# A change to a kernel

A Trainium2 kernel in Tile for eight cores. Each change is traced through the code before it is run; then its result is given, and at the end why.

## The inputs

From the reference program:

~~~python
D_MODEL = 1024
BATCH = 1
SEQ = 512
DEPTH = 2
CHUNK = 64
N_META = 16
Q_BLOCK = 128
PAD = Q_BLOCK - N_META
N_A_LAYERS = DEPTH // 2
N_B_LAYERS = DEPTH - N_A_LAYERS
RMS_EPS = 1e-6
GN_EPS = 1e-5
ROPE_THETA = 10000.0
MASK_VALUE = -1e30
RET_HEADS = 4
RET_QK_DIM = D_MODEL // RET_HEADS
RET_V_DIM = 2 * D_MODEL // RET_HEADS
RET_IN = 2 * RET_HEADS * RET_QK_DIM + 2 * RET_HEADS * RET_V_DIM
MLA_HEADS = 8
MLA_NOPE = 128
MLA_ROPE = 64
MLA_V = 128
MLA_Q_RANK = 768
MLA_KV_RANK = 512
FFN_HIDDEN = ((8 * D_MODEL + 3 * 256 - 1) // (3 * 256)) * 256
kernel_name = "yoco_retention_mla_meta_chunk_causal_trunk"
_drawn_inputs = setup_float32
def setup_float32(seed: int = 0) -> dict:
    key = jax.random.key(0)
    ks = jax.random.split(key, 24)
    f32 = jnp.float32
    res = (2 * DEPTH) ** -0.5
    def w(k, shape, fan_in, scale=1.0):
        return jax.random.normal(k, shape, f32) * (fan_in ** -0.5) * scale
    def gain(k, shape):
        return 1.0 + 0.02 * jax.random.normal(k, shape, f32)
    return {
        "x": jax.random.normal(ks[0], (BATCH, SEQ, D_MODEL), f32),
        "meta": jax.random.normal(ks[1], (N_META, D_MODEL), f32),
        "norm_mix_g": gain(ks[2], (DEPTH, D_MODEL)),
        "norm_ffn_g": gain(ks[3], (DEPTH, D_MODEL)),
        "ret_w_in": w(ks[4], (N_A_LAYERS, D_MODEL, RET_IN), D_MODEL),
        "ret_gn_g": gain(ks[5], (N_A_LAYERS, RET_HEADS * RET_V_DIM)),
        "ret_w_o": w(ks[6], (N_A_LAYERS, RET_HEADS * RET_V_DIM, D_MODEL), RET_HEADS * RET_V_DIM, res),
        "mla_norm_kv_g": gain(ks[7], (D_MODEL,)),
        "mla_w_kv_a": w(ks[8], (D_MODEL, MLA_KV_RANK + MLA_ROPE), D_MODEL),
        "mla_kv_a_norm_g": gain(ks[9], (MLA_KV_RANK,)),
        "mla_w_kv_b": w(ks[10], (MLA_KV_RANK, MLA_HEADS * (MLA_NOPE + MLA_V)), MLA_KV_RANK),
        "mla_w_q_a": w(ks[11], (N_B_LAYERS, D_MODEL, MLA_Q_RANK), D_MODEL),
        "mla_q_a_norm_g": gain(ks[12], (N_B_LAYERS, MLA_Q_RANK)),
        "mla_w_q_b": w(ks[13], (N_B_LAYERS, MLA_Q_RANK, MLA_HEADS * (MLA_NOPE + MLA_ROPE)), MLA_Q_RANK),
        "mla_w_o": w(ks[14], (N_B_LAYERS, MLA_HEADS * MLA_V, D_MODEL), MLA_HEADS * MLA_V, res),
        "ffn_w1": w(ks[15], (DEPTH, D_MODEL, FFN_HIDDEN), D_MODEL),
        "ffn_w3": w(ks[16], (DEPTH, D_MODEL, FFN_HIDDEN), D_MODEL),
        "ffn_w2": w(ks[17], (DEPTH, FFN_HIDDEN, D_MODEL), FFN_HIDDEN, res),
        "final_g": gain(ks[18], (D_MODEL,)),
    }
def setup_float32(seed=0):
    import zlib
    import numpy as np
    out = dict(_drawn_inputs(seed))
    spreads = {}
    factors = {'norm_mix_g': 4.311,
     'norm_ffn_g': 5.255,
     'ret_gn_g': 8.0,
     'mla_norm_kv_g': 8.0,
     'mla_kv_a_norm_g': 8.0,
     'mla_q_a_norm_g': 8.0,
     'final_g': 2.907}
    for name, (base, spread) in spreads.items():
        noise = np.random.default_rng([zlib.crc32(name.encode()), seed]).standard_normal(out[name].shape)
        drawn = base * np.exp(spread * noise) if base else spread * noise
        out[name] = __import__('jax').numpy.asarray(drawn.astype(out[name].dtype))
    for name, factor in factors.items():
        out[name] = (out[name] * factor).astype(out[name].dtype)
    return out
def setup_inputs():
    return {k: jnp.asarray(v).astype(jnp.bfloat16) for k, v in setup_float32(0).items()}
~~~

## The kernel

This version passes the check below. Parts that the changes do not touch are left out, as marked.

~~~python
import math
from contextlib import ExitStack
import numpy as np
import concourse.bass as bass
from concourse import mybir
from concourse.replica_groups import get_cc_xor_peer_info
G8 = [list(range(8))]
ALL = ("core_a", "core_b", "hbm")
F32 = mybir.dt.float32
F16 = mybir.dt.float16
BF = mybir.dt.bfloat16
I32 = mybir.dt.int32
AF = mybir.ActivationFunctionType
ALU = mybir.AluOpType
AX = mybir.AxisListType
SYNC = mybir.DependencyInfo(mybir.DependencyClass.Sync, mybir.DependencyReason.DATA)
def input_shard_spec():
    return {
        "ffn_w1": (None, None, ALL),
        "ffn_w3": (None, None, ALL),
        "ffn_w2": (None, ALL, None),
        "mla_w_kv_b": (None, ALL),
        "mla_w_q_b": (None, None, ALL),
        "mla_w_o": (None, ALL, None),
        "ret_gn_g": (None, ALL),
        "ret_w_o": (None, ALL, None),
    }
def _tables():
    def rope(dim):
        inv = (1.0 / (np.float32(10000.0) ** (np.arange(0, dim, 2, dtype=np.float32) / np.float32(dim)))).astype(np.float32)
        ang = np.arange(528, dtype=np.float32)[:, None] * inv[None, :]
        return np.cos(ang).astype(np.float32).T, np.sin(ang).astype(np.float32).T
    cr, sr = rope(256)
    ordr = np.concatenate([16 + np.arange(256), np.arange(16), 16 + 256 + np.arange(256)])
    ret_cs = np.stack([cr[:, ordr], sr[:, ordr]], 1).astype(np.float16)
    cm, sm = rope(64)
    c2 = np.concatenate([cm, cm], 0)
    s2 = np.concatenate([-sm, sm], 0)
    mla_x = np.concatenate([c2, s2], 0)[:, 16:].astype(np.float32)
    own = np.zeros((8, 128, 66), np.float32)
    full = np.concatenate([c2, s2], 0)
    for r in range(8):
        cols = np.concatenate([16 + 32 * r + np.arange(32), 2 * r + np.arange(2), 16 + 256 + 32 * r + np.arange(32)])
        own[r] = full[:, cols]
    dec = np.zeros((8, 128, 512), np.float32)
    decm = np.zeros((8, 16, 528), np.float32)
    for r in range(8):
        lg = math.log1p(-2.0 ** (-5.0 - (r // 2)))
        j = np.arange(128)[:, None]
        i = np.arange(512)[None, :]
        dec[r] = np.exp(lg * np.abs(i - j)) * ((i // 64) >= (j // 64)) / 16.0
        decm[r] = np.exp(lg * np.abs(ordr[None, :] - np.arange(16)[:, None])) / 16.0
    return ret_cs, mla_x, own, dec, decm
def kernel(tc, ins, outs):
    nc = tc.nc
    out = outs[0]
    t_ret, t_mla, t_own, t_dec, t_decm = [
        nc.inline_tensor(a, name=n) for a, n in zip(_tables(), ["t_ret", "t_mla", "t_own", "t_dec", "t_decm"])
    ]
    t_id = nc.inline_tensor(np.eye(128, dtype=np.float16), name="t_id")
    with ExitStack() as stack:
        sb = stack.enter_context(tc.sbuf_pool(name="sb", bufs=1))
        wk = stack.enter_context(tc.sbuf_pool(name="wk", bufs=1))
        pm = stack.enter_context(tc.psum_pool(name="pm", bufs=6))
        pt = stack.enter_context(tc.psum_pool(name="pt", bufs=2))
        ET = mybir.EngineType
        stack.enter_context(tc.manual_schedule(engines={ET.PE, ET.DVE, ET.Activation, ET.Pool, ET.SP}))
        def T(shape, dt, name):
            return sb.tile(shape, dt, name=name)
        def W(shape, dt, tag, bufs=1):
            return wk.tile(shape, dt, name=tag, tag=tag, bufs=bufs)
        clk = {"pe": 0.0, "dve": 0.0, "act": 0.0, "pool": 0.0, "dma": 0.0}
        recs, touched, avail, ring = {}, {}, {}, {"mm": [], "tp": []}
        def span(ap):
            name, off, pat = ap.tensor.name, ap.offset, ap.ap
            if not isinstance(off, int):
                return name, 0, 1 << 30
            es = 4 if ap.dtype in (F32, I32) else 2
            lo = off % pat[0][0] if pat[0][0] else off
            return name, lo * es, (lo + sum((c - 1) * st for st, c in pat[1:]) + 1) * es
        def ready(ap):
            name, lo, hi = span(ap)
            return max([t for a, b, t in recs.get(name, ()) if a < hi and b > lo], default=0.0)
        def wrote(ap, t):
            name, lo, hi = span(ap)
            recs[name] = [x for x in recs.get(name, ()) if x[0] < lo or x[1] > hi] + [(lo, hi, t)]
            touched[name] = max(touched.get(name, 0.0), t)
        def is_ap(x):
            return hasattr(x, "ap") and hasattr(x, "tensor")
        def issue(eng, out_, ins_, cost, lat):
            t = max([clk[eng], avail.get(out_.tensor.name, 0.0)] + [ready(a) for a in ins_]) + cost
            clk[eng] = t
            for a in ins_:
                touched[a.tensor.name] = max(touched.get(a.tensor.name, 0.0), t)
            wrote(out_, t + lat)
            return t
        class Queue:
            def __init__(self, eng, obj):
                self.eng, self.obj = eng, obj
            def __getattr__(self, nm):
                f = getattr(self.obj, nm)
                if nm in ("partition_id", "dma_start"):
                    return f
                def call(*args, **kw):
                    aps = [x for x in args if is_ap(x)] + [x for k, x in kw.items() if is_ap(x) and k not in ("out", "accum_out")]
                    out_ = kw["out"] if "out" in kw else aps.pop(0)
                    cols = max([1] + [math.prod(x.shape[1:]) for x in aps + [out_]])
                    slow = any(x.dtype == F32 for x in aps)
                    if self.eng == "act":
                        c = 60 + 0.83 * cols + (80 if is_ap(kw.get("scale")) else 0)
                    elif self.eng == "dve":
                        c = 65 + cols * (1.04 if slow else 0.52)
                    else:
                        c = 330 + cols * (160 if kw.get("op") == ALU.pow else 1.3)
                    t = issue(self.eng, out_, aps, c, 130.0)
                    if kw.get("accum_out") is not None:
                        wrote(kw["accum_out"], t + 130.0)
                    return f(*args, **kw)
                return call
        V, S, G = Queue("dve", nc.vector), Queue("act", nc.scalar), Queue("pool", nc.gpsimd)
        def psum_tile(pool, shape, dt, tag, bufs):
            t = pool.tile(shape, dt, tag=tag, name=tag)
            nm = t[:].tensor.name
            ring[tag].append(nm)
            if len(ring[tag]) > bufs:
                avail[nm] = touched.get(ring[tag][-1 - bufs], 0.0)
            return t
        def mm_ps(dt=F32):
            return psum_tile(pm, [128, 512 if dt == F32 else 1024], dt, "mm", 6)
        def tp_ps(dt=F16):
            return psum_tile(pt, [128, 1024], dt, "tp", 2)
        turn = {"a": 0}
        def pick(cols):
            turn["a"] = 1 - turn["a"]
            return "a" if turn["a"] else "d"
        def evict(out_, in_, cols=256):
            if pick(cols) == "a":
                S.copy(out_, in_)
            else:
                V.tensor_copy(out=out_, in_=in_)
        def evict_scaled(out_, in_, scale, cols=256):
            if pick(cols) == "a":
                S.activation(out_, in_, AF.Copy, scale=scale)
            else:
                V.tensor_scalar(out=out_, in0=in_, scalar1=scale, scalar2=None, op0=ALU.mult)
        last_mm = [None]
        def matmul(out_, lhsT, rhs, start, stop):
            cols = 1
            for c in out_.shape[1:]:
                cols *= c
            issue("pe", out_, [lhsT, rhs], max(28.0, cols / 1.95) * (4 if lhsT.dtype == F32 else 1), 200.0)
            last_mm[0] = nc.tensor.matmul(out_, lhsT=lhsT, rhs=rhs, start=start, stop=stop)
        def transpose(out_, in_, ident):
            issue("pe", out_, [in_, ident], max(30.0, out_.shape[-1] / 1.95) * (2 if in_.dtype == F32 else 1), 200.0)
            last_mm[0] = nc.tensor.transpose(out_, in_, ident)
        wz = T([128, 512], BF, "wz")
        V.memset(wz[:], 0.0)
        def warm(n, cols=512):
            ps = mm_ps()
            clk["pe"] = max(clk["pe"], avail.get(ps[:].tensor.name, 0.0))
            for _ in range(n):
                nc.tensor.matmul(ps[:, 0:cols], lhsT=wz[:, 0:128], rhs=wz[:, 0:cols], start=True, stop=True)
        pending = []
        dma_at = [0.0]
        ffw = []
        done = set()
        def load(o_, i_, ns):
            d = nc.sync.dma_start(out=o_, in_=i_)
            if last_mm[0] is not None:
                tc.add_manual_dep(d.ins, last_mm[0].ins.name, SYNC, reason="load pacing")
            clk["dma"] = max(clk["dma"], clk["pe"] + 1300) + ns
            wrote(o_, clk["dma"] + 900)
        def pump(now):
            if not pending and len(ffw) == 1 and {"ffn00", "ffn01"} <= done:
                ffw.append(load_ffn(1))
            while pending and now >= dma_at[0] and (pending[0][3] is None or pending[0][3] in done):
                o_, i_, ns, _ = pending.pop(0)
                load(o_, i_, ns)
                dma_at[0] = max(dma_at[0], now) + (1.15 if now < 45000 else 2.5) * ns
        def flush():
            while pending:
                load(*pending.pop(0)[0:3])
        class Wait:
            def __init__(self, hi=False, cond=None, stage=False, on=()):
                self.hi, self.cond, self.stage, self.on = hi, cond, stage, [a if is_ap(a) else a[:] for a in on]
        GO = Wait()
        def drive(gens):
            st = [{"g": g, "w": GO, "stage": 0, "i": i} for i, g in enumerate(gens)]
            while st:
                ok = [s for s in st if s["w"].cond is None or s["w"].cond()]
                for s in ok:
                    s["t"] = max([ready(a) for a in s["w"].on], default=0.0)
                now = clk["pe"]
                rd = [s for s in ok if s["t"] <= now + 60]
                if not rd:
                    gap = min(s["t"] for s in ok) - now
                    if gap > 300 and len(st) == 2:
                        warm(int(gap * 0.5 / 262) + 1)
                    clk["pe"] = now + gap
                    pump(now + gap)
                    continue
                s = min(rd, key=lambda s: (not s["w"].hi, s["t"] if s["w"].hi else 0, s["stage"], s["i"]))
                try:
                    s["w"] = next(s["g"])
# ... lines 205 to 207 left out
                s["stage"] += s["w"].stage
                print("CAL", s["i"], s["stage"], int(now), int(clk["pe"]), int(clk["dve"]), int(clk["act"]), int(clk["dma"]), int(s.get("t",0)), last_mm[0].ins.name)
                pump(clk["pe"])
        NO = [34, 32]
        ya = [T([128, 8, 1024], BF, "ya%d" % h) for h in range(2)]
        flat = [t[:].rearrange("p a c -> p (a c)") for t in ya]
        gat = [T([128, 8, 10 * n], F16, "gat%d" % n) for n in NO]
        xb = [T([128, 128 * n], F16, "xb%d" % n) for n in NO]
        hg = [[xb[h][:, 32 * n * c : 32 * n * c + 32 * n] for c in range(2)] for h, n in enumerate(NO)]
        a2a = [[xb[h][:, 32 * n * c : 32 * n * c + 32 * n] for c in range(2, 4)] for h, n in enumerate(NO)]
        rg = [T([128, 8, 3 * n], F32, "rg%d" % n) for n in NO]
        st_all = [T([128, 8, 6], F32, "sta0"), T([128, 8, 4], F32, "sta1")]
# ... lines 220 to 223 left out
        def sent(out_ap, ins_, nbytes):
            t = issue("pool", out_ap, ins_, 60.0, 0.0)
            clk["dma"] = max(clk["dma"], t + 500) + max(50.0, nbytes / 362.0)
            wrote(out_ap, clk["dma"] + 450)
        def exchange(out_ap, in_ap, **kw):
            s = cc.sems[slot[0]]
            slot[0] += 1
            es = 4 if in_ap.dtype == F32 else 2
            sent(out_ap, [in_ap], math.prod(in_ap.shape) * es * (8 if "repeat" in kw else 1))
            inc = cc.remote_dma_broadcast_einops(out_ap, in_ap, remote_sem=s, **kw)
            cc.wait_inc(s, inc, acquire=[out_ap])
        def pair_swap(buf):
            s = cc.sems[slot[0]]
            slot[0] += 1
            sent(buf[:], [buf[:]], 128 * 2 * buf.shape[2])
            for arm in tc.SwitchCoreId([ET.Pool], n=128):
                peer = get_cc_xor_peer_info(arm.logical, 1, node_id_4=arm.node_id_4)
                mine = buf[:, arm.logical % 2, :]
                cc.remote_dma(mine, mine, remote_sem=s, pid=peer.peer_pid, routing_id=peer.peer_routing_id, dma_engine_mask=peer.peer_dma_mask)
            cc.wait_inc(s, 16, acquire=[buf[:]])
        dma = nc.sync.dma_start
        x = ins["x"][0]
        xt = [W([128, 1024], BF, "src%d%d" % (i // 2, i % 2)) for i in range(4)]
        xm = T([16, 1024], BF, "xm")
        idh = T([128, 128], F16, "idh")
        GR = {}
        g_all = T([62, 128], BF, "g_all")
        row = 0
        gsrc = []
        for nm, ap, n in [
            ("mix", ins["norm_mix_g"].rearrange("l (a b) -> (l a) b", b=128), 16),
            ("gn", ins["ret_gn_g"][0].rearrange("(a b) -> a b", b=128), 2),
# ... lines 256 to 260 left out
        ]:
            GR[nm] = (row, n)
            gsrc.append((g_all[row : row + n, :], ap))
            row += n
        ng = row
        for nm in ("mix", "ffn"):
            a0 = GR[nm][0]
            GR[nm + "0"], GR[nm + "1"] = (a0, 8), (a0 + 8, 8)
        g_mix0 = T([8, 128], BF, "g_mix0")
        nc.gpsimd.dma_start(out=g_mix0[:], in_=ins["norm_mix_g"][0].rearrange("(a b) -> a b", b=128))
        S.dma_start(out=idh[:], in_=t_id[:, :])
        dma(out=xt[0][:], in_=x[0:128, :])
        S.dma_start(out=xm[:], in_=ins["meta"][:, :])
        dma(out=xt[1][:], in_=x[128:256, :])
        pid = nc.sync.partition_id()
        hd = pid // 2
        w_in = ins["ret_w_in"][0]
        def W_load(name, ap, kt, cols, step=8):
            step = min(step, kt)
            t = T([128, kt, cols], BF, name)
            v = ap.rearrange("(k p) c -> p k c", p=128)
            for k in range(0, kt, step):
                dma(out=t[:, k : k + step, :], in_=v[:, k : k + step, :])
            return t
        wqk = W_load("wqk", w_in[:, bass.ds((pid % 2) * 1024 + hd * 256, 256)], 8, 256, 4)
        dma(out=xt[2][:], in_=x[256:384, :])
        dma(out=xt[3][:], in_=x[384:512, :])
        rcs = T([128, 2, 528], F16, "rcs")
        dma(out=rcs[:], in_=t_ret[:, :, :])
        wv = W_load("wv", w_in[:, bass.ds(pid * 256 + 2048, 256)], 8, 256)
        dec = T([128, 512], F32, "dec")
        dma(out=dec[:], in_=t_dec[bass.ds(pid, 1), :, :].rearrange("o p c -> (o p) c"))
        decm = T([16, 528], F32, "decm")
        dma(out=decm[:], in_=t_decm[bass.ds(pid, 1), :, :].rearrange("o p c -> (o p) c"))
# ... lines 295 to 299 left out
        dma(out=xo[0:32, :], in_=x[bass.ds(pid * 32, 32), :])
        dma(out=xo[32:34, :], in_=ins["meta"][bass.ds(pid * 2, 2), :])
        dma(out=xo[34:66, :], in_=x[bass.ds(pid * 32 + 256, 32), :])
        own_cs = T([128, 66], F32, "own_cs")
        dma(out=own_cs[:], in_=t_own[bass.ds(pid, 1), :, :].rearrange("o p c -> (o p) c"))
        def later(out_, in_, nbytes, need=None):
            pending.append((out_, in_, nbytes / 330.0, need))
        def later_w(name, ap, kt, cols, alloc=None, step=2, pool=sb, at=None):
            if at is None:
                t = pool.tile([128, kt, alloc or cols], BF, name=name)
            else:
                t = flat[at[0]][:, at[1] : at[1] + kt * (alloc or cols)].rearrange("p (k c) -> p k c", k=kt)
            v = ap.rearrange("(k p) c -> p k c", p=128)
            for k in range(0, kt, step):
                later(t[:, k : k + step, 0:cols], v[:, k : k + step, :], 256.0 * step * cols)
            return t
        def load_ffn(l):
            a = later_w("w1", ins["ffn_w1"][l], 8, 352, step=2, pool=wk)
            b = later_w("w3", ins["ffn_w3"][l], 8, 352, step=2, pool=wk)
            c = W([128, 3, 1024], BF, "w2")
            for k in range(2):
                later(c[:, k, :], ins["ffn_w2"][l, 128 * k : 128 * k + 128, :], 262144.0)
            later(c[0:96, 2, :], ins["ffn_w2"][l, 256:352, :], 196608.0)
            return a, b, c
# ... lines 324 to 329 left out
        wkvb = later_w("wkvb", ins["mla_w_kv_b"], 4, 256, step=4, at=(0, 6144))
# ... lines 331 to 339 left out
        ones_f = T([128, 128], F32, "ones_f")
# ... lines 341 to 356 left out
        V.tensor_copy(out=idb[:], in_=idh[:])
        V.tensor_copy(out=idf[:], in_=idh[:])
        gT = T([128, 64], F32, "gT")
        gT0 = T([128, 8], F32, "gT0")
        def g_of(nm):
            a, n = GR[nm]
            return gT[:, a : a + n]
# ... lines 364 to 378 left out
        def bc_mid(ap2, k):
            return ap2.unsqueeze(1).to_broadcast([128, k, ap2.shape[1]])
        def bc_last(ap2, n):
            return ap2.unsqueeze(2).to_broadcast([128, ap2.shape[1], n])
        NT = [272, 256]
        coff = [0, 272]
        A2A_NS, A2A_GAP, STAT_NS = 1900.0, 900.0, 2000.0
        def tok_tiles(half):
            return [(0, 128), (1, 128), (4, 16)] if half == 0 else [(2, 128), (3, 128)]
        def tcol(i):
            return 256 if i == 4 else 128 * (i % 2)
        hT = [T([128, 8, 34], F32, "hT0"), T([128, 8, 32], F32, "hT1")]
# ... lines 391 to 395 left out
        KT = T([128, 528], F16, "KT")
        KR = T([64, 528], F16, "KR")
        VV = T([128, 5, 128], F16, "VV")
# ... lines 399 to 401 left out
        def col_sums(ps, o, sq):
            kt, n = sq.shape[1], sq.shape[2]
            for k in range(kt):
                matmul(ps[:, o : o + n], ones_b[:], sq[:, k, :], k == 0, k == kt - 1)
        def mean_rstd(half, sq, dim):
            n = sq.shape[2]
            v = W([128, n], F32, "ms%d" % half)
            ps = mm_ps()
            col_sums(ps, 0, sq)
            V.tensor_scalar(out=v[:], in0=ps[:, 0:n], scalar1=1.0 / dim, scalar2=1e-6, op0=ALU.mult, op1=ALU.add)
            return newton_rsqrt(v[:], n, "%d" % half)
        def pre_gain(dst, h, g):
            V.tensor_tensor(out=dst, in0=h, in1=bc_last(g, h.shape[2]), op=ALU.mult)
        def view8(t, w):
            if len(t.shape) == 3:
                t = t[:].rearrange("p r c -> p (r c)")
            return t[:, 0 : 8 * w].rearrange("p (r c) -> p r c", r=8)
# ... lines 419 to 435 left out
        def apply(dst, t, rstd):
            V.tensor_tensor(out=dst, in0=t[:], in1=bc_mid(rstd, t.shape[1]), op=ALU.mult)
        def out_proj(half, n, nk, lhs, rhs):
            N = 8 * n
# ... lines 440 to 463 left out
        def norm_gather(half, n, gname, red):
            g = g_of(gname)
            X = []
            def consume(c, h, cs):
                hn = W([128, 4, n], F16, "hn%d%d" % (half, c))
                pre_gain(hn[:], h, g[:, cs])
                def send():
                    dst = view8(hg[half][c], 4 * n)
                    exchange(dst, hn[:].rearrange("p d t -> p (d t)"), repeat="R p f -> S p R f")
                    X.append(dst.rearrange("p r (d t) -> p r d t", t=n))
                return hn, send
# ... lines 475 to 483 left out
        def prep(half, fill=()):
# ... lines 485 to 498 left out
        def x_square(half, ti, eng):
            i, p = tok_tiles(half)[ti]
            src = xm[:] if i == 4 else xt[i][:]
            s = ss[half][0:p, ti : ti + 1]
            if eng == "a":
                S.activation(junk_a[0:p, :], src, AF.Square, accum_out=s)
            else:
                V.scalar_tensor_tensor(out=junk_d[0:p, :], in0=src, scalar=1.0, in1=src, op0=ALU.mult, op1=ALU.mult, accum_out=s)
        def x_rstd(half):
            tiles = tok_tiles(half)
            nt = len(tiles)
            s = ss[half]
            V.tensor_scalar(out=s[:], in0=s[:], scalar1=1.0 / 1024, scalar2=1e-6, op0=ALU.mult, op1=ALU.add)
            xst[half] = newton_rsqrt(s[:], nt, "x%d" % half), T([128, nt, 128], F16, "dgx%d" % half)
        def x_diag(half):
            rs, dgs = xst[half]
            for ti, (i, p) in enumerate(tok_tiles(half)):
                V.tensor_scalar(out=dgs[0:p, ti, 0:p], in0=idh[0:p, 0:p], scalar1=rs[0:p, ti : ti + 1], scalar2=None, op0=ALU.mult)
        def tables(half, dgs):
            n = NT[half]
            ps = mm_ps()
            for ti, (i, p) in enumerate(tok_tiles(half)):
                matmul(ps[:, tcol(i) : tcol(i) + p], ones_b[0:p, :], dgs[0:p, ti, 0:p], True, True)
            tab = T([128, 2, n], F16, "tab%d" % half)
            V.tensor_tensor(out=tab[:], in0=rcs[:, :, coff[half] : coff[half] + n], in1=bc_mid(ps[:, 0:n], 2), op=ALU.mult)
            return tab
        def vproj(half, ti):
            i, p = tok_tiles(half)[ti]
            ps = mm_ps()
            for k in range(8):
                matmul(ps[0:p, 0:256], hnT[half][:, k, tcol(i) : tcol(i) + p], wv[:, k, :], k == 0, k == 7)
            return ps
        def v_evict(half, ti, ps):
            i, p = tok_tiles(half)[ti]
            S.activation(Vt[0:p, i, :], ps[0:p, 0:256], AF.Copy, scale=xst[half][0][0:p, ti : ti + 1])
        def qk_proj(half):
            n = NT[half]
            raw = W([128, 2, n], F16, "raw%d" % half, 2)
            for m in range(2):
                ps = mm_ps()
                for k in range(8):
                    matmul(ps[:, 0:n], wqk[:, k, 128 * m : 128 * m + 128], hnT[half][:, k, :], k == 0, k == 7)
                S.copy(raw[:, m, :], ps[:, 0:n])
            return raw
# ... lines 543 to 555 left out
        def gate(half, ti):
            i, p = tok_tiles(half)[ti]
            ps = mm_ps()
            for k in range(8):
                matmul(ps[0:p, 0:256], hnT[half][:, k, tcol(i) : tcol(i) + p], wg[:, k, :], k == 0, k == 7)
            S.activation(sg[0:p, i, :], ps[0:p, 0:256], AF.Silu, scale=xst[half][0][0:p, ti : ti + 1])
# ... lines 562 to 587 left out
        def load_now(n):
            for _ in range(n):
                load(*pending.pop(0)[0:3])
        def finish_start():
            tp = tp_ps(BF)
            transpose(tp[:, 0:ng], g_all[0:ng, :], idb[0:ng, 0:ng])
            V.tensor_copy(out=gT[:, 0:ng], in_=tp[:, 0:ng])
            tpx = tp_ps(BF)
            for d in range(8):
                transpose(tpx[:, 66 * d : 66 * d + 66], xo[:, 128 * d : 128 * d + 128], idb[0:66, 0:66])
            tv = tpx[:, 0:528].rearrange("p (d t) -> p d t", t=66)
            S.copy(hT[0][:], tv[:, :, 0:34])
            S.copy(hT[1][:], tv[:, :, 34:66])
        def retention(half):
            n = NT[half]
            tiles = tok_tiles(half)
            if half:
                yield Wait(cond=lambda: "core0" in done)
                for ti in range(2):
                    v_evict(1, ti, vproj(1, ti))
# ... lines 608 to 612 left out
                yield GO
            yield Wait(hi=True, on=[qk[half]])
            osg = W([128, 3, 256], F16, "fa%d" % half)
            q0 = 256 * half
            scs = {}
            ps = mm_ps()
            for k in range(2):
                matmul(ps[0:16, 0:n], kT[0][:, k, 256:272], qT[half][:, k, :], k == 0, k == 1)
            scm = T([16, n], F16, "scm%d" % half)
            V.tensor_tensor(out=scm[:], in0=ps[0:16, 0:n], in1=decm[:, coff[half] : coff[half] + n], op=ALU.mult)
            for j in range(2 * half + 2):
                lo = max(128 * j, q0)
                w = q0 + 256 - lo
                ps = mm_ps()
                for k in range(2):
                    matmul(ps[:, 0:w], kT[j // 2][:, k, 128 * (j % 2) : 128 * (j % 2) + 128], qT[half][:, k, lo - q0 : 256], k == 0, k == 1)
                s = T([128, w], F16, "sc%d_%d" % (half, j))
                V.tensor_tensor(out=s[:], in0=ps[:, 0:w], in1=dec[:, lo - 128 * j : lo - 128 * j + w], op=ALU.mult)
                scs[j] = (s, lo)
                yield GO
            ops = []
            if half == 0:
                gate(0, 1)
            yield Wait(hi=half == 0, on=[s, Vt])
            for ti, (i, p) in enumerate(tiles):
                ps = mm_ps()
                last = i == 4
                matmul(ps[0:p, 0:256], scm[:, tcol(i) : tcol(i) + p], Vt[0:16, 4, :], True, last)
                if not last:
                    for j in range(i + 1):
# ... lines 643 to 651 left out
            if half == 0:
                gate(0, 2)
            for ti, (i, p) in enumerate(tiles):
                V.tensor_tensor(out=osg[0:p, ti, :], in0=ops[ti][0:p, 0:256], in1=sg[0:p, i, :], op=ALU.mult)
            done.add("core%d" % half)
            yield Wait(hi=True, on=[st_all[half]])
            nt = len(tiles)
            s0 = st_all[half][:, bass.ds(vpb, 1), :].rearrange("p a (t b) -> p (a t) b", b=2)
            s1 = st_all[half][:, bass.ds(vpb + 1, 1), :].rearrange("p a (t b) -> p (a t) b", b=2)
            nmu, df, va = W([128, nt], F32, "mu%d" % half), W([128, nt], F32, "df%d" % half), W([128, nt], F32, "va%d" % half)
            sm = W([128, nt, 2], F32, "smv%d" % half)
            V.tensor_tensor(out=df[:], in0=s0[:, :, 0], in1=s1[:, :, 0], op=ALU.subtract)
            V.tensor_tensor(out=sm[:], in0=s0, in1=s1, op=ALU.add)
            V.scalar_tensor_tensor(out=df[:], in0=df[:], scalar=0.25, in1=df[:], op0=ALU.mult, op1=ALU.mult)
            V.tensor_scalar(out=nmu[:], in0=sm[:, :, 0], scalar1=-0.5, scalar2=None, op0=ALU.mult)
            V.scalar_tensor_tensor(out=va[:], in0=sm[:, :, 1], scalar=0.5, in1=df[:], op0=ALU.mult, op1=ALU.add)
            V.tensor_scalar(out=va[:], in0=va[:], scalar1=1e-5, scalar2=None, op0=ALU.add)
            gr = newton_rsqrt(va[:], nt, "g%d" % half)
            yield Wait(hi=True, on=[gr])
            actT = T([128, 2, 8, NO[half]], F16, "actT%d" % half)
            gg = g_of("gn")
            ng_ = W([128, nt], F32, "ngn%d" % half)
            G.tensor_tensor(out=ng_[:], in0=nmu[:], in1=gr[:], op=ALU.mult)
            dg = W([128, nt, 2, 128], F16, "gnd%d" % half)
            for ti, (i, p) in enumerate(tiles):
                V.tensor_scalar(out=dg[0:p, ti, 0, 0:p], in0=idh[0:p, 0:p], scalar1=gr[0:p, ti : ti + 1], scalar2=None, op0=ALU.mult)
                S.activation(dg[0:p, ti, 1, 0:p], idh[0:p, 0:p], AF.Copy, scale=ng_[0:p, ti : ti + 1])
            yield Wait(hi=True, on=[dg, osg])
            ps = mm_ps()
            pe = mm_ps() if half == 0 else None
            for v in range(2):
                for ti, (i, p) in enumerate(tiles):
                    o_ = pe[:, 16 * v : 16 * v + 16] if i == 4 else ps[:, 256 * v + tcol(i) : 256 * v + tcol(i) + p]
                    matmul(o_, osg[0:p, ti, 128 * v : 128 * v + 128], dg[0:p, ti, 0, 0:p], True, False)
                    matmul(o_, sg[0:p, i, 128 * v : 128 * v + 128], dg[0:p, ti, 1, 0:p], False, True)
            for v in range(2):
                evict_scaled(actT[:, v, :, 0:32], ps[:, 256 * v : 256 * v + 256].rearrange("p (r t) -> p r t", t=32), gg[:, v : v + 1])
            if half == 0:
                for v in range(2):
                    evict_scaled(actT[:, v, :, 32:34], pe[:, 16 * v : 16 * v + 16].rearrange("p (r t) -> p r t", t=2), gg[:, v : v + 1])
            yield Wait(hi=True, on=[actT])
            return (yield from out_proj(half, NO[half], 2, lambda k, d: wro[:, k, 128 * d : 128 * d + 128], lambda k: actT[:, k, :, :]))
        def ffn(half, n, l, X):
            yield Wait(cond=lambda: len(ffw) > l)
            X, R = X
            w1, w3, w2 = ffw[l]
            N = 8 * n
            a = W([128, 3, N], F16, "fa%d" % half)
            ft = W([128, 6, N], F16, "ft%d" % half)
            for m in range(3):
                c = 128 if m < 2 else 96
                u1, u3 = mm_ps(), mm_ps()
                for k in range(8):
                    matmul(u1[0:c, 0:N], w1[:, k, 128 * m : 128 * m + c], X(k), k == 0, k == 7)
                v1, s, v3 = [ft[:, 3 * (m % 2) + z, :].rearrange("p (r t) -> p r t", t=n) for z in range(3)]
                V.tensor_tensor(out=v1[0:c], in0=u1[0:c, 0:N].rearrange("p (r t) -> p r t", t=n), in1=R[0:c], op=ALU.mult)
                S.activation(s[0:c], v1[0:c], AF.Silu)
                yield GO
                for k in range(8):
                    matmul(u3[0:c, 0:N], w3[:, k, 128 * m : 128 * m + c], X(k), k == 0, k == 7)
                V.tensor_tensor(out=v3[0:c], in0=u3[0:c, 0:N].rearrange("p (r t) -> p r t", t=n), in1=R[0:c], op=ALU.mult)
                V.tensor_tensor(out=a[0:c, m, :].rearrange("p (r t) -> p r t", t=n), in0=s[0:c], in1=v3[0:c], op=ALU.mult)
                if m < 2:
                    yield GO
            if l == 0 and half == 0:
                partner_cols()
            if l == 0 and half == 1:
                S.activation(junk_a[0:1, 0:1], ones_f[0:1, 0:1], AF.Exp)
            yield Wait(on=[a])
            red = yield from out_proj(
                half, n, 3,
                lambda k, d: w2[0 : (128 if k < 2 else 96), k, 128 * d : 128 * d + 128],
                lambda k: a[0 : (128 if k < 2 else 96), k, :],
            )
            done.add("ffn%d%d" % (l, half))
            return red
        def partner_cols():
            flush()
            G.tensor_copy(out=wkva[:, :, 576:608], in_=wkva[:, :, 544:576])
            G.tensor_copy(out=wkva[:, :, 608:640], in_=wkva[:, :, 512:544])
            G.tensor_copy(out=wqb[:, :, 192:224], in_=wqb[:, :, 160:192])
            G.tensor_copy(out=wqb[:, :, 224:256], in_=wqb[:, :, 128:160])
        def mla_a(half, red):
            n = NO[half]
            hq, hk = W([128, 8, n], F16, "hq%d" % half), W([128, 8, n], F16, "hk%d" % half)
            def consume(c, h, cs):
                pre_gain(hk[:, cs, :], h, g_of("kv")[:, cs])
                pre_gain(hq[:, cs, :], h, g_of("mix1")[:, cs])
            sq = yield from absorb(half, n, red, consume)
            yield Wait(hi=True, on=[sq, hk])
            pm3 = mm_ps()
            col_sums(pm3, 0, sq)
            pk = mm_ps()
            for m in range(5):
                for k in range(8):
# ... lines 747 to 750 left out
            pkv = pk[:, 0 : 5 * n].rearrange("p (m t) -> p m t", t=n)
            pre_gain(c[:, 6:10, :], pkv[:, 0:4, :], g_of("kva"))
            s4, s6 = W([128, 4, n], BF, "sq%d0" % half), W([128, 6, n], BF, "sq%d1" % half)
            S.activation(s4[:], pkv[:, 0:4, :], AF.Square)
            pq = mm_ps()
            for m in range(6):
                if m == 3:
                    yield Wait(hi=True)
                for k in range(8):
                    matmul(pq[:, m * n : m * n + n], wqa[:, k, 128 * m : 128 * m + 128], hq[:, k, :], k == 0, k == 7)
            pqv = pq[:, 0 : 6 * n].rearrange("p (m t) -> p m t", t=n)
            pre_gain(c[:, 0:6, :], pqv, g_of("qa"))
            exchange(gat[half][:], c[:].rearrange("p m t -> p (m t)"), repeat="R p f -> S p R f")
            S.activation(s6[:], pqv, AF.Square)
            v, e0 = W([128, 3 * n], F32, "ms%d" % half), W([128, n], F32, "vr%d" % half)
            V.tensor_scalar(out=v[:, 0:n], in0=pm3[:, 0:n], scalar1=1.0 / 1024, scalar2=1e-6, op0=ALU.mult, op1=ALU.add)
            V.tensor_scalar(out=e0[:], in0=v[:, 0:n], scalar1=1e-6, scalar2=None, op0=ALU.mult)
            o0 = 34 * half
            kr = W([64, n], F32, "kr%d" % half)
            t1, t2 = W([64, n], F32, "kr1%d" % half), W([64, n], F32, "kr2%d" % half)
            V.tensor_tensor(out=t1[:], in0=pkv[0:64, 4, :], in1=own_cs[0:64, o0 : o0 + n], op=ALU.mult)
            V.tensor_tensor(out=t2[:], in0=pkv[64:128, 4, :], in1=own_cs[64:128, o0 : o0 + n], op=ALU.mult)
            V.memset(kx[64:128, 2, :], 0.0)
            V.tensor_tensor(out=kr[:], in0=t1[:], in1=t2[:], op=ALU.add)
            yield Wait(hi=True, on=[s4, s6])
            col_sums(pm3, n, s4)
            col_sums(pm3, 2 * n, s6)
            for z, dim in ((1, 512.0), (2, 768.0)):
                V.scalar_tensor_tensor(out=v[:, z * n : z * n + n], in0=pm3[:, z * n : z * n + n], scalar=1.0 / dim, in1=e0[:], op0=ALU.mult, op1=ALU.add)
            rr = W([64, n], F32, "rr%d" % half)
            newton_rsqrt(v[:], 3 * n, "a%d" % half, outs=[(kx[:, 0:2, :].rearrange("p a t -> p (a t)"), n, 3 * n)])
            y, a = nrt["a%d" % half]
            V.scalar_tensor_tensor(out=rr[:], in0=a[0:64, 0:n], scalar=1.5, in1=y[0:64, 0:n], op0=ALU.add, op1=ALU.mult)
            V.tensor_tensor(out=kx[0:64, 2, :], in0=kr[:], in1=rr[:], op=ALU.mult)
            yield Wait(hi=True, on=[kx])
            exchange(rg[half][:], kx[:].rearrange("p m t -> p (m t)"), repeat="R p f -> S p R f")
            yield Wait(hi=True, on=[gat[half]])
            return half
        scale = 192.0 ** -0.5
        def mla_attn(half, C):
            n = NO[half]
            x0 = 16 + 256 * half
            C = gat[half][:].rearrange("p r (m t) -> p r m t", t=n)
            R2 = rg[half][:].rearrange("p r (m t) -> p r m t", t=n)
            cv = W([128, 4, NT[half]], F16, "rt%d" % half)
            for k in range(4):
                evict(cv[:, k, 0:256].rearrange("p (r t) -> p r t", t=32), C[:, :, 6 + k, 0:32], 130)
            if half == 0:
                S.copy(cv[:, :, 256:272].rearrange("p k (r t) -> p k r t", t=2), C[:, :, 6:10, 32:34].rearrange("p r k t -> p k r t"))
            qn, qr = T([128, 256], F16, "qn%d" % half), T([64, 256], F16, "qr%d" % half)
            p0, p1 = mm_ps(), mm_ps()
            for j, ps in ((1, p1), (0, p0)):
                for k in range(6):
                    matmul(ps[:, 0:256], wqb[:, k, 128 * j : 128 * j + 128], C[:, :, k, 0:32], k == 0, k == 5)
            tab = mcs[:, 256 * half : 256 * half + 256]
            t1, t2 = W([64, 256], F32, "na%d0" % half), W([64, 256], F32, "na%d1" % half)
            V.tensor_tensor(out=t1[:], in0=p1[0:64, 0:256], in1=tab[0:64], op=ALU.mult)
            V.tensor_tensor(out=t2[:], in0=p1[64:128, 0:256], in1=tab[64:128], op=ALU.mult)
            S.copy(qn[:], p0[:, 0:256])
            V.tensor_tensor(out=qr[:], in0=t1[:], in1=t2[:], op=ALU.add)
            ps = mm_ps()
            for k in range(4):
                matmul(ps[:, 0 : 8 * n], wkvb[:, k, 0:128], C[:, :, 6 + k, :], k == 0, k == 3)
            yield Wait(hi=True, stage=True, on=[rg[half]])
            tiles = tok_tiles(half)
            def v3(ap):
                return ap.rearrange("p (r t) -> p r t", t=32)
            pv = ps[:, 0 : 8 * n].rearrange("p (r t) -> p r t", t=n)
            V.tensor_tensor(out=v3(KT[:, x0 : x0 + 256]), in0=pv[:, :, 0:32], in1=R2[:, :, 0, 0:32], op=ALU.mult)
            if half == 0:
                V.tensor_tensor(out=KT[:, 0:16].rearrange("p (r t) -> p r t", t=2), in0=pv[:, :, 32:34], in1=R2[:, :, 0, 32:34], op=ALU.mult)
                S.copy(KR[:, 0:16].rearrange("p (r t) -> p r t", t=2), R2[0:64, :, 2, 32:34])
            S.copy(v3(KR[:, x0 : x0 + 256]), R2[0:64, :, 2, 0:32])
            rv = W([128, 5], F32, "rv%d" % half)
            rk = W([1, 2, 272], F32, "rk%d" % half)
            pr = mm_ps()
            def token_scales(z, sc):
                for ti, (i, p) in enumerate(tiles[0 : 3 - z]):
                    matmul(pr[0:p, 3 * z + ti : 3 * z + ti + 1], rk[:, z, tcol(i) : tcol(i) + p], ones_f[0:1, 0:1], True, True)
                    c_ = 3 * z + ti
                    S.activation(rv[0:p, c_ : c_ + 1], pr[0:p, c_ : c_ + 1], AF.Copy, scale=sc)
            for z in (1, 0):
                S.copy(v3(rk[:, z, 0:256]), R2[0:1, :, z, 0:32])
            if half == 0:
                S.copy(rk[:, 0, 256:272].rearrange("p (r t) -> p r t", t=2), R2[0:1, :, 0, 32:34])
            done.add("kt%d" % half)
            yield Wait(hi=True, cond=lambda: "kt0" in done, on=[KT[:, x0 : x0 + 256], KR[:, x0 : x0 + 256], qr, qn, rk])
            oT = T([128, 256], F16, "oT%d" % half)
            es, dgs = [], []
            info = []
            for tt in range(2):
                Tq = 2 * half + tt
                nk = 16 + 128 * (Tq + 1)
                segs = [(0, nk)] if nk <= 512 else [(0, 264), (264, 528)]
                qs = slice(128 * tt, 128 * tt + 128)
                mx, nm, sm, rc = [W([128, 2], F32, "%s%d%d" % (z, half, tt)) for z in ("mx", "nm", "sm", "rc")]
                sps = []
                for si, (a, b) in enumerate(segs):
                    ps = mm_ps()
                    last = b == nk
                    matmul(ps[:, 0 : b - a], qn[:, qs], KT[:, a:b], True, False)
                    matmul(ps[:, 0 : b - a], qr[:, qs], KR[:, a:b], False, not last)
                    if last:
                        matmul(ps[:, nk - 64 - a : nk - a], ma[:], mb[:], False, True)
                    V.tensor_reduce(out=mx[:, si : si + 1], in_=ps[:, 0 : b - a], axis=AX.X, op=ALU.max)
                    sps.append(ps)
                if tt == 0:
                    token_scales(1, scale)
                if len(segs) == 2:
                    V.tensor_tensor(out=mx[:, 0:1], in0=mx[:, 0:1], in1=mx[:, 1:2], op=ALU.max)
                V.tensor_scalar(out=nm[:, 0:1], in0=mx[:, 0:1], scalar1=rv[:, 3 + tt : 4 + tt], scalar2=-1.0, op0=ALU.mult, op1=ALU.mult)
                e = W([128, 528], F16, "%s%d" % (("e", "fa")[tt], half))
                info.append((segs, sps, nm, sm, rc, e))
            for tt, (segs, sps, nm, sm, rc, e) in enumerate(info):
                for si, (a, b) in enumerate(segs):
                    S.activation(e[:, a:b], sps[si][:, 0 : b - a], AF.Exp, bias=nm[:, 0:1], scale=rv[:, 3 + tt : 4 + tt], accum_out=sm[:, si : si + 1])
                es.append(e)
            token_scales(0, 1.0)
            for ti, (i, p) in enumerate(tiles):
                ps = mm_ps()
                for k in range(4):
                    matmul(ps[0:p, 0:128], cv[:, k, tcol(i) : tcol(i) + p], wkvb[:, k, 128:256], k == 0, k == 3)
                S.activation(VV[0:p, i, :], ps[0:p, 0:128], AF.Copy, scale=rv[0:p, ti : ti + 1])
            done.add("kv%d" % half)
            yield Wait(hi=True, cond=lambda: "kv0" in done, on=es)
            for tt, (segs, sps, nm, sm, rc, e) in enumerate(info):
                if len(segs) == 2:
                    V.tensor_tensor(out=sm[:, 0:1], in0=sm[:, 0:1], in1=sm[:, 1:2], op=ALU.add)
                V.reciprocal(out=rc[:, 0:1], in_=sm[:, 0:1])
                dg = W([128, 128], F16, "dg%d%d" % (half, tt))
                V.tensor_scalar(out=dg[:], in0=idh[:], scalar1=rc[:, 0:1], scalar2=None, op0=ALU.mult)
                dgs.append(dg)
            yield Wait(hi=True, on=dgs)
            eTs = []
            for tt in range(2):
                Tq = 2 * half + tt
                e, dg = es[tt], dgs[tt]
                eT = W([128, 5, 128], F16, "raw%d" % half, 2)
                ps = mm_ps()
                for j in range(Tq + 1):
                    matmul(ps[:, 128 * j : 128 * j + 128], e[:, 16 + 128 * j : 144 + 128 * j], dg[:], True, True)
                pe = mm_ps()
                matmul(pe[0:16, 0:128], e[:, 0:16], dg[:], True, True)
                S.copy(eT[:, 0 : Tq + 1, :], ps[:, 0 : 128 * (Tq + 1)].rearrange("p (j q) -> p j q", q=128))
                V.tensor_copy(out=eT[0:16, 4, :], in_=pe[0:16, 0:128])
                eTs.append(eT)
                yield Wait(hi=True, on=[] if tt == 0 else eTs)
            for tt in range(2):
                Tq = 2 * half + tt
                eT = eTs[tt]
                po = mm_ps()
                matmul(po[:, 0:128], VV[0:16, 4, :], eT[0:16, 4, :], True, False)
                for j in range(Tq + 1):
                    matmul(po[:, 0:128], VV[:, j, :], eT[:, j, :], False, j == Tq)
                S.copy(oT[:, 128 * tt : 128 * tt + 128], po[:, 0:128])
            if half:
                S.activation(junk_a[0:1, 0:1], ones_f[0:1, 0:1], AF.Silu)
            yield Wait(hi=True, on=[oT])
            return (yield from out_proj(half, 32, 1, lambda k, d: wo[:, 128 * d : 128 * d + 128], lambda k: oT[:]))
        def final(half, red):
            t = W([128, 8, 32], F32, "na%d0" % half)
            tps = [mm_ps(), mm_ps()]
            def consume(c, h, cs):
                pre_gain(t[:, cs, :], h, g_of("fin")[:, cs])
            sq = yield from absorb(half, 32, red, consume)
            yield Wait(hi=True, on=[sq])
            pst = mm_ps()
            for k in range(8):
                matmul(pst[0:32, 0:1], sq[:, k, :], ones_b[:, 0:1], k == 0, k == 7)
            v = W([32, 1], F32, "fv%d" % half)
            V.tensor_scalar(out=v[:], in0=pst[0:32, 0:1], scalar1=1.0 / 1024, scalar2=1e-6, op0=ALU.mult, op1=ALU.add)
            for d in range(8):
                transpose(tps[d // 4][0:32, 128 * (d % 4) : 128 * (d % 4) + 128], t[:, d, :], idf[:])
            rf = newton_rsqrt(v[:], 1, "f%d" % half, 32)
            yo = W([32, 1024], BF, "junka" if half else "junkd")
            S.activation(yo[:, 0:512], tps[0][0:32, :], AF.Copy, scale=rf[0:32, 0:1])
            V.tensor_scalar(out=yo[:, 512:1024], in0=tps[1][0:32, :], scalar1=rf[0:32, 0:1], scalar2=None, op0=ALU.mult)
            yield Wait(hi=True, on=[yo])
            yg = ya[half][0:32]
            exchange(yg, yo[:], repeat="R p f -> S p R f")
            nc.sync.dma_start(out=out[0, 256 * half : 256 * half + 256, :].rearrange("(r p) c -> p r c", p=32), in_=yg)
        def program(half):
            red = yield from retention(half)
            X = yield from norm_gather(half, NO[half], "ffn0", red)
            red = yield from ffn(half, NO[half], 0, X)
            C = yield from mla_a(half, red)
            red = yield from mla_attn(half, C)
            X = yield from norm_gather(half, 32, "ffn1", red)
            red = yield from ffn(half, 32, 1, X)
            yield from final(half, red)
# ... lines 941 to 944 left out
~~~

## The check

Each version is built for the chip and then run in the instruction-level simulator with its race detector on. The run must end, and the outputs must be finite and agree with the reference within bounds. A version can fail by a data race, a semaphore race, a deadlock, NaN or inf, wrong values, a read of memory that it has not written, or a refusal by the build. The simulator fills memory that was never written with NaN and refuses most reads of bytes that still belong to an earlier tile. Tile gives a tile its slot at its first write; tiles of one tag take their slots in the order in which the code first writes them, while other ready work may be reordered; a deadlock over slots is found when the kernel is built. The race detector takes semaphore waits and drains, with what follows from them, as order. Queue order serves between TensorE's matmuls and transposes, except in the row-tile case below; on another engine it does not order a compute instruction's write after an earlier compute instruction's read, whatever the distance. It also counts as data races, when nothing orders them, two engines on one PSUM bank and 32-partition quadrant, reads included; two matmuls from different row tiles of one tiling mode into one bank and quadrant; and two Pool instructions in which different Q7 cores both read or both write the same 16 partitions, the cores being counted from each operand's start partition. A wait on an engine's compute instruction covers its earlier compute instructions. Most reads of SBUF or PSUM bytes last written under another tensor's name are refused, padding included.

## Change 1, to the kernel above

~~~diff
--- before.py
+++ after.py
@@ -69,7 +69,7 @@
             return sb.tile(shape, dt, name=name)
         def W(shape, dt, tag, bufs=1):
             return wk.tile(shape, dt, name=tag, tag=tag, bufs=bufs)
-        clk = {"pe": 0.0, "dve": 0.0, "act": 0.0, "pool": 0.0, "dma": 0.0}
+        clk = {e: 4200.0 for e in ("pe", "dve", "act", "pool", "dma")}
         recs, touched, avail, ring = {}, {}, {}, {"mm": [], "tp": []}
         def span(ap):
             name, off, pat = ap.tensor.name, ap.offset, ap.ap
@@ -787,6 +787,9 @@
             yield Wait(hi=True, on=[gat[half]])
             return half
         scale = 192.0 ** -0.5
+        scale_f = T([1, 1], F32, "scale_f")
+        V.memset(scale_f[:], scale)
+        rkey = T([128, 5], F32, "rkey")
         def mla_attn(half, C):
             n = NO[half]
             x0 = 16 + 256 * half
@@ -811,8 +814,16 @@
             ps = mm_ps()
             for k in range(4):
                 matmul(ps[:, 0 : 8 * n], wkvb[:, k, 0:128], C[:, :, 6 + k, :], k == 0, k == 3)
+            tiles = tok_tiles(half)
+            yield Wait(hi=True, on=[cv])
+            pvv = mm_ps()
+            for ti, (i, p) in enumerate(tiles):
+                for k in range(4):
+                    matmul(pvv[0:p, 128 * ti : 128 * ti + 128], cv[:, k, tcol(i) : tcol(i) + p], wkvb[:, k, 128:256], k == 0, k == 3)
+            S.copy(VV[:, 2 * half : 2 * half + 2, :], pvv[:, 0:256].rearrange("p (a c) -> p a c", c=128))
+            if half == 0:
+                S.copy(VV[0:16, 4, :], pvv[0:16, 256:384])
             yield Wait(hi=True, stage=True, on=[rg[half]])
-            tiles = tok_tiles(half)
             def v3(ap):
                 return ap.rearrange("p (r t) -> p r t", t=32)
             pv = ps[:, 0 : 8 * n].rearrange("p (r t) -> p r t", t=n)
@@ -821,20 +832,19 @@
                 V.tensor_tensor(out=KT[:, 0:16].rearrange("p (r t) -> p r t", t=2), in0=pv[:, :, 32:34], in1=R2[:, :, 0, 32:34], op=ALU.mult)
                 S.copy(KR[:, 0:16].rearrange("p (r t) -> p r t", t=2), R2[0:64, :, 2, 32:34])
             S.copy(v3(KR[:, x0 : x0 + 256]), R2[0:64, :, 2, 0:32])
-            rv = W([128, 5], F32, "rv%d" % half)
-            rk = W([1, 2, 272], F32, "rk%d" % half)
+            rv = W([128, 2], F32, "rv%d" % half)
             pr = mm_ps()
-            def token_scales(z, sc):
-                for ti, (i, p) in enumerate(tiles[0 : 3 - z]):
-                    matmul(pr[0:p, 3 * z + ti : 3 * z + ti + 1], rk[:, z, tcol(i) : tcol(i) + p], ones_f[0:1, 0:1], True, True)
-                    c_ = 3 * z + ti
-                    S.activation(rv[0:p, c_ : c_ + 1], pr[0:p, c_ : c_ + 1], AF.Copy, scale=sc)
-            for z in (1, 0):
-                S.copy(v3(rk[:, z, 0:256]), R2[0:1, :, z, 0:32])
+            for tt in range(2):
+                for z in range(2):
+                    matmul(pr[:, 2 * z + tt : 2 * z + tt + 1], R2[0:1, 4 * tt : 4 * tt + 4, 1 - z, 0:32], (ones_f if z else scale_f)[0:1, 0:1], True, True)
             if half == 0:
-                S.copy(rk[:, 0, 256:272].rearrange("p (r t) -> p r t", t=2), R2[0:1, :, 0, 32:34])
+                matmul(pr[0:16, 4:5], R2[0:1, :, 0, 32:34], ones_f[0:1, 0:1], True, True)
+            S.copy(rv[:], pr[:, 0:2])
+            S.copy(rkey[:, 2 * half : 2 * half + 2], pr[:, 2:4])
+            if half == 0:
+                S.copy(rkey[0:16, 4:5], pr[0:16, 4:5])
             done.add("kt%d" % half)
-            yield Wait(hi=True, cond=lambda: "kt0" in done, on=[KT[:, x0 : x0 + 256], KR[:, x0 : x0 + 256], qr, qn, rk])
+            yield Wait(hi=True, cond=lambda: "kt0" in done, on=[KT[:, x0 : x0 + 256], KR[:, x0 : x0 + 256], qr, qn])
             oT = T([128, 256], F16, "oT%d" % half)
             es, dgs = [], []
             info = []
@@ -854,23 +864,15 @@
                         matmul(ps[:, nk - 64 - a : nk - a], ma[:], mb[:], False, True)
                     V.tensor_reduce(out=mx[:, si : si + 1], in_=ps[:, 0 : b - a], axis=AX.X, op=ALU.max)
                     sps.append(ps)
-                if tt == 0:
-                    token_scales(1, scale)
                 if len(segs) == 2:
                     V.tensor_tensor(out=mx[:, 0:1], in0=mx[:, 0:1], in1=mx[:, 1:2], op=ALU.max)
-                V.tensor_scalar(out=nm[:, 0:1], in0=mx[:, 0:1], scalar1=rv[:, 3 + tt : 4 + tt], scalar2=-1.0, op0=ALU.mult, op1=ALU.mult)
+                V.tensor_scalar(out=nm[:, 0:1], in0=mx[:, 0:1], scalar1=rv[:, tt : tt + 1], scalar2=-1.0, op0=ALU.mult, op1=ALU.mult)
                 e = W([128, 528], F16, "%s%d" % (("e", "fa")[tt], half))
                 info.append((segs, sps, nm, sm, rc, e))
             for tt, (segs, sps, nm, sm, rc, e) in enumerate(info):
                 for si, (a, b) in enumerate(segs):
-                    S.activation(e[:, a:b], sps[si][:, 0 : b - a], AF.Exp, bias=nm[:, 0:1], scale=rv[:, 3 + tt : 4 + tt], accum_out=sm[:, si : si + 1])
+                    S.activation(e[:, a:b], sps[si][:, 0 : b - a], AF.Exp, bias=nm[:, 0:1], scale=rv[:, tt : tt + 1], accum_out=sm[:, si : si + 1])
                 es.append(e)
-            token_scales(0, 1.0)
-            for ti, (i, p) in enumerate(tiles):
-                ps = mm_ps()
-                for k in range(4):
-                    matmul(ps[0:p, 0:128], cv[:, k, tcol(i) : tcol(i) + p], wkvb[:, k, 128:256], k == 0, k == 3)
-                S.activation(VV[0:p, i, :], ps[0:p, 0:128], AF.Copy, scale=rv[0:p, ti : ti + 1])
             done.add("kv%d" % half)
             yield Wait(hi=True, cond=lambda: "kv0" in done, on=es)
             for tt, (segs, sps, nm, sm, rc, e) in enumerate(info):
@@ -891,8 +893,8 @@
                     matmul(ps[:, 128 * j : 128 * j + 128], e[:, 16 + 128 * j : 144 + 128 * j], dg[:], True, True)
                 pe = mm_ps()
                 matmul(pe[0:16, 0:128], e[:, 0:16], dg[:], True, True)
-                S.copy(eT[:, 0 : Tq + 1, :], ps[:, 0 : 128 * (Tq + 1)].rearrange("p (j q) -> p j q", q=128))
-                V.tensor_copy(out=eT[0:16, 4, :], in_=pe[0:16, 0:128])
+                V.tensor_tensor(out=eT[:, 0 : Tq + 1, :], in0=ps[:, 0 : 128 * (Tq + 1)].rearrange("p (j q) -> p j q", q=128), in1=bc_last(rkey[:, 0 : Tq + 1], 128), op=ALU.mult)
+                S.activation(eT[0:16, 4, :], pe[0:16, 0:128], AF.Copy, scale=rkey[0:16, 4:5])
                 eTs.append(eT)
                 yield Wait(hi=True, on=[] if tt == 0 else eTs)
             for tt in range(2):
~~~

### Trace

1. Diff in order.
 - `clk`: all five scheduling clocks start at 4200.0 instead of 0.0.
 - New `sb` tiles `scale_f` [1,1] F32, memset on V, and `rkey` [128,5] F32.
 - `tiles` moves up. A `Wait` on `cv` is added. One PSUM tile `pvv` (tag `mm`) takes all value projections, and S copies it unscaled into `VV`.
 - `rv` shrinks to [128,2]. `rk` and `token_scales` go. Matmuls read `R2` directly into `pr` columns 0..4, and S copies fill `rv` and `rkey`.
 - The wait after `kt` drops `rk`.
 - `rv` indices change from `3 + tt` to `tt`. The old value loop goes.
 - `eT` eviction becomes a V multiply by `rkey` and an S activation with `scale=rkey[0:16, 4:5]`.

2. Clock. `clk` feeds only the ordering model (`issue`, `drive`, `pump` and the helpers `warm`, `load` and `sent`). `dma_at` still starts at 0, so `now >= dma_at[0]` holds at the first `pump` as before, and the 45000 test shifts by 4200. Could a load be issued before its buffer is free? Buffers are gated by `done` entries, such as `{"ffn00", "ffn01"} <= done`, and by Tile's dependencies, not by time. Some of `drive` is left out. On the printed lines only the interleaving can change.

3. `scale_f`. `V.memset(scale_f[:], scale)` goes through `Queue.call`: `aps` holds one AP, it is popped as `out_`, and `cols` is 1. It is written in the kernel body, before `mla_attn` can be entered, and its one byte range is read as `[0:1, 0:1]`. The write precedes the read under the same name.

4. `pvv`, half 0. `tiles` is (0,128),(1,128),(4,16).
 - ti=0 writes columns 0:128 on 128 partitions from `cv` columns 0:128; ti=1 writes 128:256; ti=2 writes `pvv[0:16, 256:384]` from `cv` 256:272.
 - The columns end at 384 of 512, inside one bank.
 - Does the `start` of ti=1 spoil ti=0? By the Trainium skill's PSUM page a first matmul clears bits over bank and quadrants, not data; the ti=0 group ended at k=3, so nothing further accumulates there.
 - The copies read `pvv[:, 0:256]` and `pvv[0:16, 256:384]`, all written. The destinations are `VV[:, 0:2]` and `VV[0:16, 4]`.
 - `cv` 256:272 comes from the `if half == 0` copy above.

5. `pvv`, half 1. Tiles (2,128),(3,128) use `tcol` 0 and 128 and `pvv` columns 0:256, and the copy goes to `VV[:, 2:4]`. Later reads are `VV[:, j]` for j up to 3, and `VV[0:16, 4]`. Half 1 passes `"kv0" in done` first, which half 0 adds after its own copies, so those writes precede the reads in program order and Tile adds the engine waits.

6. `pr`. Per tt and z, lhsT is `R2[0:1, 4*tt : 4*tt+4, 1-z, 0:32]`, shape [1,4,32], so K=1 and M=128; rhs is [1,1] fp32; the output is `pr[:, 2*z+tt]`.
 - tt=0,z=0: column 0, plane 1. tt=0,z=1: column 2, plane 0. tt=1 gives columns 1 and 3.
 - Which planes are they? `newton_rsqrt` writes `kx[:, 0:2]` from columns n to 3n of `v`: z=1 with 512.0 is plane 0 (key rank), z=2 with 768.0 is plane 1 (query rank). Its body is partly left out, but the old `rk` used plane 1 with `scale` for queries and plane 0 for values. This agrees.
 - Token order: r in 4tt..4tt+3, 32 each, gives token 32r+t, which is tile tt's 128 rows.
 - Meta: `R2[0:1, :, 0, 32:34]` is [1,8,2], M=16, token 2r+t, into `pr[0:16, 4]`.

7. Is a stationary operand with two free dimensions legal? The strides are 3n and 1, on partition 0 only. The SBUF page describes an operand as one start address with step and count pairs in a 4-D layout, later dimensions being element steps inside the partition. Twelve bytes times n between blocks is far below the 16-bit step bound. A builder check on lhsT rank is not visible, so this is a residual risk. All `pr` matmuls start at row 0, so no two row tiles meet in the bank. The [1,1] moving operand has the shape that `ones_f[0:1, 0:1]` already had.

8. Who fills `rg` before PE reads it? `exchange(rg[half][:], ...)` ends with `cc.wait_inc(..., acquire=[out_ap])`, and the PE read follows in program order after `Wait(... on=[rg[half]])`. All of 0:32 and 32:34 lie inside n=34; half 1 reads 0:32 of n=32. No later printed write hits `rg`.

9. `rv` and `rkey`. `rv[:, tt : tt + 1]` is scaled query rstd on 128 partitions. `rkey` half 0 writes 0:2 and `[0:16, 4]`; half 1 writes 2:4.
 - Reads `rkey[:, 0 : Tq + 1]`: half 0 Tq=0,1 reads up to 0:2; half 1 Tq=2,3 reads 0:3 and 0:4, half 0's part being recorded before `kt0`.
 - Column 4 is read on 16 partitions only. No NaN is reached.

10. `eT` operands. The V multiply has one PSUM input and one SBUF broadcast [128,Tq+1,128], and writes fp16 to SBUF, so the rule of one PSUM tensor input is kept. The partition of `ps` at this stage is the key, so a per-key scale on tile j is correct; `pe` takes the meta scale. S on `pe` uses a [16,1] pointer scale. The bank of `ps` is read by V alone and that of `pe` by S alone.

11. Values. Before, V rows carried the key rstd; now the transposed probabilities do, giving the same product. Is fp16 exceeded by unscaled `VV`? `c` already travels in fp16 and `wkvb` has fan-in 512 with unit variance gain, so `VV` has about the size of `c`. Scaled weights become smaller by the rstd; uniform weights near 1/528 times some 0.01 to 0.1 stay above the subnormal step 6e-8 by hundreds. The loss is small.

12. PSUM slots. Can six `mm` slots block? Across the new `Wait(hi=True, on=[cv])` only `ps` is live, p0 and p1 having been read; that equals what is live at the `rg` wait. `pvv` and `pr` are written and read without a yield between, whereas `pr` formerly stayed live through the scores. Half 1's four score tiles now coexist with fewer. `out_proj` and `absorb` are partly left out, but their holdings are not altered. The removed `rk` also frees SBUF, so space does not grow.

13. Weighing. No race, unwritten read or slot cycle appears. The riskiest new access is the direct PE read of `R2` as a two-dimensional stationary operand; its data is closed by `acquire=[out_ap]` and its shape by step 7's operand layout. The forecast is that the version passes, with a builder refusal as the main remaining doubt.

Verdict before the run: it passes the check (chance of passing: 77 in 100).

### Result

The version was refused by the build.

~~~text
AssertionError: matmul: the stationary operand (lhsT) lowers to [[816, 1], [102, 4], [1, 32]], which must be a [K, M] pattern with exactly one free dimension (got 3 dims including the partition dim); slice or rearrange lhsT so its free dims merge (the compiler back end: "RHS AP can only have one free dimension")
~~~

## Trying a fix

Step 7 left the rank of `lhsT` as a residual risk; the build refuses it. The pattern is half 0's `R2[0:1, 4 * tt : 4 * tt + 4, 1 - z, 0:32]`: rows of 8 * 102 = 816 elements, four blocks 3 * 34 = 102 apart, 32 elements each. Since 102 is not 32, the two free dimensions cannot merge. Half 1's blocks lie 96 apart, and the meta operand `R2[0:1, :, 0, 32:34]` has eight runs of two, so both have the same fault. The change set it off by dropping `rk`. A repair has to supply contiguous stationary rows. Separate matmuls per block would serve the 32-token runs, but not meta outputs starting at partitions 2r, so compact copies serve all three.

~~~diff
--- before.py
+++ after.py
@@ -834,10 +834,16 @@
             S.copy(v3(KR[:, x0 : x0 + 256]), R2[0:64, :, 2, 0:32])
             rv = W([128, 2], F32, "rv%d" % half)
+            rk = W([1, 528], F32, "rk%d" % half)
+            for z, o in ((1, 272), (0, 0)):
+                S.copy(v3(rk[:, o : o + 256]), R2[0:1, :, z, 0:32])
+            if half == 0:
+                S.copy(rk[:, 256:272].rearrange("p (r t) -> p r t", t=2), R2[0:1, :, 0, 32:34])
             pr = mm_ps()
             for tt in range(2):
                 for z in range(2):
-                    matmul(pr[:, 2 * z + tt : 2 * z + tt + 1], R2[0:1, 4 * tt : 4 * tt + 4, 1 - z, 0:32], (ones_f if z else scale_f)[0:1, 0:1], True, True)
+                    o = 272 * (1 - z) + 128 * tt
+                    matmul(pr[:, 2 * z + tt : 2 * z + tt + 1], rk[:, o : o + 128], (ones_f if z else scale_f)[0:1, 0:1], True, True)
             if half == 0:
-                matmul(pr[0:16, 4:5], R2[0:1, :, 0, 32:34], ones_f[0:1, 0:1], True, True)
+                matmul(pr[0:16, 4:5], rk[:, 256:272], ones_f[0:1, 0:1], True, True)
             S.copy(rv[:], pr[:, 0:2])
             S.copy(rkey[:, 2 * half : 2 * half + 2], pr[:, 2:4])
~~~

Every stationary row is now one contiguous run of 128 or 16 elements, fully written before PE reads it. Each `rk` takes 2112 bytes against 2176 in the original; the two savings of 64 bytes cover `scale_f` and `rkey`, even padded. The early value projections, the `scale_f` factor and the late key scale stay. Remaining doubts are slot order across the new `cv` wait and fp16 size of unscaled `VV`; both look small. Chance of passing: 84 in 100.

The patched version passed the check.

The pass confirms that compact `rk` rows satisfy the builder and that the rest of the change meets the check; the patched version was not run on a chip. The patch cures the fault for the check. It gives up the direct reads of `R2`, restoring three ScalarE copies in half 0 and two in half 1. The try says that a repair "has to supply contiguous stationary rows"; the message asks only for exactly one free dimension, and contiguous rows are one way to have it. The pass does not test the space argument for the 528-column `rk` alone.

## Why change 1 failed

The rule is the builder's: a stationary operand must be a `[K, M]` pattern with exactly one free dimension, and two free dimensions merge only where the outer step equals the inner step times the inner count, here 32. Before the change the copies into `rk` protected these lines, because `token_scales` passed `rk[:, z, tcol(i) : tcol(i) + p]`, one contiguous run.

On a chip. The build refuses this version, so no program exists and nothing reaches a chip.

The trace in hindsight. Step 7 went wrong. It asked the right question about "a stationary operand with two free dimensions" and had the steps right, 3n and 1. It then leaned on the SBUF page's general 4-D operand layout, which does not settle what the builder accepts as lhsT. It set the rest aside as a "residual risk", and step 13 closed the shape by the same layout.

The printed code pointed the other way. The kernel before the change copied `R2` into `rk` first, and every other printed lhsT is likewise a single run, while strided blocks such as `C[:, :, 6 + k, :]` appear only as the moving operand. The removed copies were therefore the place to ask what they had secured.

Step 2 says that "only the interleaving can change". The number of `warm` matmuls can change too, since `drive` computes it from `gap`, and so can the instruction that a load is paced behind; the patched version passed with both. Step 12 counts "four score tiles" in half 1, without harm. There are three, since Tq = 2 gives nk = 400 and one segment, and Tq = 3 gives nk = 528 and two.

To carry over. When a change drops a staging copy and feeds a strided view straight to a matmul as lhsT, lower the view to steps and counts and check that its free dimensions merge into one, since the builder demands a `[K, M]` pattern there.
